# A change to a kernel

A Trainium2 kernel in raw Bass. Each change is traced through the code before it is run; then its result is given, and at the end why.

## The inputs

From the reference program:

~~~python
D_MODEL = 1024
BATCH = 1
SEQ = 512
DEPTH = 1
HG_HEADS = 8
HG_DK = 128
HG_DV = D_MODEL // HG_HEADS
HG_CHUNK = 32
NSA_HEADS = 8
NSA_GROUPS = 2
NSA_REP = NSA_HEADS // NSA_GROUPS
NSA_DK = 128
NSA_DV = 128
CMP_BLOCK = 32
CMP_STRIDE = 16
CMP_HIDDEN = 128
SLC_BLOCK = 64
SLC_TOPK = 16
WINDOW = 512
Q_BLOCK = 64
FORCE_SCORE = 1e4
REL_BUCKETS = 32
REL_MAX_DIST = 128
N_GROUPS = 4
EXP_PER_GROUP = 8
N_EXPERTS = N_GROUPS * EXP_PER_GROUP
TOPK_IN_GROUP = 2
D_EXPERT = D_MODEL // 2
MOE_BLOCK = 128
ALPHA = (2 * DEPTH) ** 0.25
BETA = (8 * DEPTH) ** -0.25
SPLITS = (HG_HEADS * HG_DK, HG_HEADS * HG_DK, HG_HEADS * HG_DV, HG_HEADS * HG_DV,
          NSA_HEADS * NSA_DK,
          NSA_GROUPS * NSA_DK, NSA_GROUPS * NSA_DV,
          NSA_GROUPS * NSA_DK, NSA_GROUPS * NSA_DV,
          NSA_GROUPS * NSA_DK, NSA_GROUPS * NSA_DV,
          3 * NSA_HEADS, D_MODEL, D_MODEL)
D_IN = sum(SPLITS)
ATTN_HEADS = 8
HEAD_DIM = 64
ATTN_WIDTH = ATTN_HEADS * HEAD_DIM
def setup_inputs(seed=0):
    out = dict(first_inputs(seed))
    for name, value in second_inputs(seed + 1).items():
        if name != "x":
            out[name + "_2"] = value
    return out
def setup_inputs(seed=0):
    import zlib
    import numpy as np
    out = dict(_drawn_inputs(seed))
    spreads = {}
    factors = {'b_in': 5.132,
     'hg_lb_logits': 3.791,
     'hg_norm_w': 4.41,
     'cmp_pos_k': 8.0,
     'cmp_w1_k': 3.522,
     'cmp_b1_k': 8.0,
     'cmp_w2_k': 3.661,
     'cmp_pos_v': 5.787,
     'cmp_b1_v': 8.0,
     'rel_bias': 2.907,
     'router_grp_b': 8.0,
     'router_exp_b': 5.01,
     'norm_mix_g_2': 8.0,
     'norm_ffn_g_2': 5.503,
     'norm_final_g_2': 2.893,
     'b_fgate_2': 8.0,
     'b_router_group_2': 8.0,
     'b_router_expert_2': 8.0}
    for name, (base, spread) in spreads.items():
        noise = np.random.default_rng([zlib.crc32(name.encode()), seed]).standard_normal(out[name].shape)
        drawn = base * np.exp(spread * noise) if base else spread * noise
        out[name] = __import__('jax').numpy.asarray(drawn.astype(out[name].dtype))
    for name, factor in factors.items():
        out[name] = (out[name] * factor).astype(out[name].dtype)
    return out
~~~

## The kernel

This version passes the check below. Parts that the changes do not touch are left out, as marked.

~~~python
from contextlib import ExitStack
import concourse.bass as bass
import numpy as np
from concourse import mybir
F32 = mybir.dt.float32
I32 = mybir.dt.int32
U32 = mybir.dt.uint32
ALU = mybir.AluOpType
ACT = mybir.ActivationFunctionType
AX = mybir.AxisListType
P = 128
SEQ = 512
D = 1024
TC = SEQ // P
KC = D // P
HEADS = 8
HG_CHUNK = 32
# ... lines 18 to 31 left out
N_EXP = N_GRP * PER_GRP
SLOTS = 64
PASSES = SEQ // SLOTS
PAIRS = N_EXP // 2
# ... lines 36 to 51 left out
def pack_consts():
# ... lines 53 to 55 left out
    ident = (p == j)
    before = (p < j)
# ... lines 58 to 64 left out
    first = np.broadcast_to(np.arange(N_EXP, 0, -1)[None, :], (P, N_EXP))
# ... lines 66 to 87 left out
    at, out = 0, {}
# ... lines 89 to 92 left out
class Kit:
# ... lines 94 to 99 left out
    def sb(self, ctx, name, shape, dt=F32):
        return ctx.enter_context(self.nc.sbuf_tensor(name, shape, dt))
# ... lines 102 to 108 left out
        if not any(owner is ctx for owner, _ in self.owned):
# ... lines 110 to 132 left out
    def const(self, name, a=0, b=None):
        at, n = self.const_at[name]
        return self.consts[:, at + a:at + (n if b is None else b)]
class RestOfModulation:
    GROUP = 3
    GROUPS = 48 // GROUP
    SLOTS = 3
# ... lines 140 to 191 left out
        self.shift = k.sb(ctx, "ln0_shift", [P, TC])
# ... lines 193 to 198 left out
        self.x_loaded = [k.sem(ctx, f"first_x_loaded{c}") for c in range(TC)]
# ... lines 200 to 202 left out
        self.sig_ready = k.sem(ctx, "first_sig_ready")
# ... lines 204 to 235 left out
        for kc in range(3, KC):
# ... lines 237 to 272 left out
        for kc in range(2):
            turned(kc)
        for kc in range(KC):
# ... lines 276 to 292 left out
        for kc in range(KC):
# ... lines 294 to 319 left out
        for kc in range(KC):
# ... lines 321 to 331 left out
    def __init__(self, k, ctx, tag, count, source, inside=None):
# ... lines 333 to 337 left out
        self.source = source
# ... lines 339 to 343 left out
def persistent(k, ctx):
    k.consts = k.sb(ctx, "consts", [P, k.n_consts])
    k.cols = k.sb(ctx, "cols", [P, k.n_cols])
    k.rows = k.sb(ctx, "rows", [P, k.n_rows])
    k.x = k.sb(ctx, "x", [P, TC, D])
    k.xn_at = k.here()
    k.xn = k.sb(ctx, "xn", [P, TC, D])
    k.hT_at = k.here()
# ... lines 352 to 363 left out
    k.kept_rows = [k.nc.dram_tensor(f"kept_rows{n}", [SEQ, D], F32, kind="Internal").ap() for n in range(2)]
# ... lines 365 to 368 left out
def recurrence(k, gate, squares, first_slices, rest, key_slices, proj):
# ... lines 370 to 372 left out
    with ExitStack() as ctx:
# ... lines 374 to 392 left out
        S = {n: k.sem(ctx, "hg_" + n) for n in names}
        slices = "qfgv"
        S.update({"loaded_" + a: first_slices.loaded[s] for s, a in enumerate(slices)})
        with nc.Block() as block:
# ... lines 397 to 408 left out
            def _(pe):
# ... lines 410 to 451 left out
                def scores_and_updates(n, first):
# ... lines 453 to 462 left out
                    for c in range(TC):
                        for r in range(QC):
                            rows = slice(r * HG_CHUNK, (r + 1) * HG_CHUNK)
# ... lines 466 to 634 left out
class HeadNorm:
    def __init__(self, k, ctx, gate, squares):
        self.k, self.gate, self.squares = k, gate, squares
# ... lines 638 to 652 left out
    def scale(self, act, h):
# ... lines 654 to 680 left out
def key_values(k, kvT, v_tok, gates, k_cmp, v_cmp, rest, ahead, gate, squares, queries, q_projected, pair, send_tables):
# ... lines 682 to 687 left out
    with ExitStack() as ctx:
# ... lines 689 to 707 left out
        S = {n: k.sem(ctx, "kv_" + n) for n in names}
        first_v = [kvT[:, 2 * s:2 * s + 2, :].rearrange("p g t -> p (g t)").rearrange("p (j l) -> p j l", l=SUB) for s in range(2)]
        second_v = [w[s].rearrange("p k j -> p (k j)").rearrange("p (j l) -> p j l", l=SUB) for s in range(2)]
        with nc.Block() as block:
# ... lines 712 to 726 left out
            def _(pool):
                for group in range(rest.SLOTS, rest.GROUPS):
                    pool.wait_ge(rest.second_used, group - rest.SLOTS + 1)
# ... lines 730 to 788 left out
            def _(act):
# ... lines 790 to 807 left out
                act.activation(sig[:], pre[:], ACT.Sigmoid).then_inc(S["sig_ready"], 1)
            @block.vector
            def _(dve):
# ... lines 811 to 844 left out
                dve.wait_ge(S["sig_ready"], 1)
# ... lines 846 to 850 left out
def sparse_attention(k, onT, ahead, gate, squares, rest, pair, hidden, send_next):
# ... lines 852 to 854 left out
    with ExitStack() as ctx:
# ... lines 856 to 865 left out
        S = {n: k.sem(ctx, "at_" + n) for n in names}
# ... lines 867 to 915 left out
        with nc.Block() as block:
# ... lines 917 to 998 left out
            def _(act):
                act.activation(q_bias[:], k.col("b_in", 32, 8), ACT.Copy, scale=ATT_SCALE).then_inc(S["bias_ready"], 1)
                act.wait_ge(S["bias_ready"], 1)
                def keep_q(h, s):
                    act.wait_ge(S["q_projected"], h + 1)
                    act.activation(q[s][:], proj[:, :], ACT.Identity, bias=q_bias[:, bass.ds(h, 1)], scale=ATT_SCALE).then_inc(S["q_kept"], 1)
# ... lines 1005 to 1042 left out
            def _(dve):
# ... lines 1044 to 1066 left out
                def normalized(h, u):
# ... lines 1068 to 1077 left out
                    else:
# ... lines 1079 to 1083 left out
                        dve.tensor_tensor(blk, blk, k.const("cmp_ok"), ALU.mult).then_inc(S["p_ready"], 1)
# ... lines 1085 to 1119 left out
    def __init__(self, src, sums, last=None):
# ... lines 1121 to 1129 left out
def merge_branches(k, ohT, onT, mergedT, hidden, first_slices, memory, weights, begun):
    nc = k.nc
    STEPS = [(jp, s) for jp in range(KC // 2) for s in range(4)]
    with ExitStack() as ctx:
# ... lines 1134 to 1139 left out
        source = (hidden, hidden, Halves(ohT, own[0]), Halves(onT, own[1]))
# ... lines 1141 to 1143 left out
        S = {n: k.sem(ctx, f"mg_{n}") for n in names.split()}
# ... lines 1145 to 1152 left out
        with nc.Block() as block:
# ... lines 1154 to 1164 left out
            def _(pool):
# ... lines 1166 to 1168 left out
                for results in k.results:
                    pool.dma_start(results.rearrange("(r p) d -> p r d", p=P),
                                   zeros[:].unsqueeze(1).broadcast_to([P, 2 * TC, D])).then_inc(zeroed, 16)
# ... lines 1172 to 1221 left out
            def _(dve):
# ... lines 1223 to 1242 left out
                for n, (jp, s) in enumerate(STEPS):
# ... lines 1244 to 1268 left out
                    gate = sig[s - 2]
# ... lines 1270 to 1284 left out
KB = 1024
SLOT = 16 * KB
N_SLOTS = 9
SMALL = 2048
NOWHERE = 4096
class Map:
# ... lines 1291 to 1297 left out
    def at(self, name, offset, shape, dt=F32):
        self.count += 1
        return self.k.nc.alloc_sbuf_tensor_at(f"{name}_{self.count}", shape, dt, offset=offset)
# ... lines 1301 to 1304 left out
    def slot(self, name, s, shape):
# ... lines 1306 to 1316 left out
    def __init__(self, k, ctx, tag, eps, mean_square=False):
# ... lines 1318 to 1325 left out
    def half(self, dve, c, h, source=None):
# ... lines 1327 to 1345 left out
class MixOut:
    def __init__(self, k, ctx, tag, memory, banks, weights, source, gate, plus, residual, affine, scale, shift, w_router, kept_rows, early):
        self.early = early
        self.k, self.weights, self.source = k, weights, source
        self.gate, self.plus, self.residual = gate, plus, residual
        self.affine, self.scale, self.shift, self.w_router = affine, scale, shift, w_router
        self.ps, self.turn_ps, self.logits_ps = banks[0:4], banks[4:6], banks[6]
        self.kept_rows = kept_rows
        at = memory.base
# ... lines 1355 to 1363 left out
        self.S = {n: k.sem(ctx, f"{tag}_{n}") for n in names.split()}
# ... lines 1365 to 1372 left out
    def sync(self, sp):
        if self.affine is not None:
            for row, name in ((self.g, 0), (self.b, 1)):
                sp.dma_start(row[:], self.k.i["norm_rows"][self.affine + name:self.affine + name + 1, :].broadcast_to([P, D])).then_inc(self.rows_loaded, 16)
    def tensor(self, pe):
        k, S = self.k, self.S
        for j in range(KC):
            last = pe.transpose(self.turn_ps[j // 4][:, j % 4 * P:(j % 4 + 1) * P], self.gate[:, j:j + 1].broadcast_to([P, P]), k.const("ident"))
        last.then_inc(S["gain_turned"], 1)
# ... lines 1382 to 1419 left out
        if self.affine is not None:
            self.keep_warm(pe, 4)
            logits(2)
            self.keep_warm(pe, 3)
            turned(3)
            self.keep_warm(pe, 5)
        else:
# ... lines 1427 to 1433 stand in the diff
            pe.matmul(self.ps[0][:, 0:P], ident, ident, start=True, stop=True, skip_group_check=True)
    def scalar(self, act):
        k, S = self.k, self.S
        def kept(c):
            act.wait_ge(S["turned"], c + 1)
            for kc in range(4 if self.shared(c) else KC):
                last = act.activation(k.hT[:, kc, c * P:(c + 1) * P], self.turn_ps[kc // 4][:, kc % 4 * P:(kc % 4 + 1) * P], ACT.Identity,
                                      scale=self.scale[:, kc:kc + 1], bias=self.shift[:, kc:kc + 1])
            last.then_inc(S["kept_low"], 1)
        for c in range(TC):
# ... lines 1444 to 1448 left out
            act.dma_start(self.kept_rows[c * P:(c + 1) * P, :], k.xn[:, c, :]).then_inc(self.stored, 16)
        kept(TC - 1)
    def vector(self, dve):
        k, S, gain = self.k, self.S, self.gain
        dve.wait_ge(S["gain_turned"], 1)
# ... lines 1454 to 1462 left out
        for c in range(TC):
            first, last_norm = self.norms[0], self.norms[-1]
            x = k.x[:, c, :]
            for h in range(2):
# ... lines 1467 to 1469 left out
                dve.tensor_tensor(k.xn[:, c, cut], self.ps[n % 4][:, :], gain[:, cut], ALU.mult).then_inc(S["part_free"], 1)
# ... lines 1471 to 1478 left out
            if self.affine is not None:
# ... lines 1480 to 1489 left out
                dve.tensor_scalar(k.xn[:, c, :], x, last_norm.mv[:, c, 0:1], last_norm.rstd[:, c:c + 1], ALU.subtract, ALU.mult).then_inc(S["scaled"], 1)
            else:
                last_norm.inverse(dve, c)
                dve.tensor_scalar(k.xn[:, c, :], x, last_norm.rstd[:, c:c + 1], None, ALU.mult).then_inc(S["scaled"], 1)
        high(TC - 1)
class Route:
    def __init__(self, k, ctx, tag, memory, logits_ps, count_ps, table_ps, logits_done, bias_row):
        self.k, self.logits_done, self.bias_row = k, logits_done, bias_row
        self.logits_ps, self.count_ps, self.table_ps = logits_ps, count_ps, table_ps
        at = memory.base + 4 * KB
# ... lines 1500 to 1512 left out
        self.chosen = tiles["chosen"][:].rearrange("p (c n) -> p c n", c=TC)
        self.values = tiles["values"][:].rearrange("p (s k n) -> p s k n", s=2 * TC, k=3)
        self.placed = tiles["placed"][:].rearrange("p (s n) -> p s n", n=SLOTS)
# ... lines 1516 to 1518 left out
        self.earlier = k.sb(ctx, f"{tag}_earlier", [P, 2 * TC])
        self.share = k.sb(ctx, f"{tag}_share", [P, 2 * TC])
        self.mostf = k.sb(ctx, f"{tag}_mostf", [P, 1])
        self.most = k.sb(ctx, f"{tag}_most", [P, 1], I32)
# ... lines 1523 to 1529 stand in the diff
        pe.wait_ge(S["chosen_ready"], 1)
        pe.matmul(counts[:, 0:N_EXP], k.const("before"), self.chosen[:, 0, :], start=True, stop=True, skip_group_check=True)
        for b in range(TC):
            later = counts[:, (b + 1) * N_EXP:(TC + 1) * N_EXP].rearrange("p (c n) -> p c n", n=N_EXP)
            pe.matmul(later, k.const("ones"), self.chosen[:, b, :].unsqueeze(1).broadcast_to([P, TC - b, N_EXP]), start=(b == 0), stop=False,
# ... lines 1535 to 1542 stand in the diff
            for e in range(2):
                v = self.values[:, s, 0:2, :].rearrange("p k (m e) -> p e k m", e=2)[:, e]
                last = pe.matmul(self.table_ps[e * SLOTS:(e + 1) * SLOTS, 0:2 * PAIRS].rearrange("p (k m) -> p k m", k=2),
                                 self.placed[:, s, :], v, start=(s == 0), stop=(s == 2 * TC - 1), skip_group_check=True)
        last.then_inc(self.S["rows_placed"], 1)
    def place_shares(self, pe, j):
        pe.wait_ge(self.S["shares_ready"], 1)
        for s in range(2 * TC):
            for e in range(2):
                v = self.values[:, s, 2, :].rearrange("p (m e) -> p e m", e=2)[:, e]
                last = pe.matmul(self.count_ps[e * SLOTS:(e + 1) * SLOTS, (TC + 1) * N_EXP:(TC + 1) * N_EXP + PAIRS],
                                 self.placed[:, s, :], v, start=(s == 0), stop=(s == 2 * TC - 1), skip_group_check=True)
        last.then_inc(self.S["shares_placed"], 1)
    def scalar(self, act):
        S = self.S
        act.wait_ge(S["shifted"], 1)
        act.activation(self.ge[:], self.ge[:], ACT.Exp).then_inc(S["risen"], 1)
        act.wait_ge(S["shifted"], 2)
        act.activation(self.small["d"][:], self.small["d"][:], ACT.Exp).then_inc(S["risen"], 1)
    def vector(self, dve):
        k, S, small, lg, pen, el, goh = self.k, self.S, self.small, self.lg, self.pen, self.el, self.goh
# ... lines 1564 to 1572 left out
            dve.tensor_tensor(out, out, k.const("first", 0, n).unsqueeze(1).broadcast_to([P, TC, n]), ALU.mult)
# ... lines 1574 to 1583 left out
        dve.tensor_tensor(self.ge[:], lg[:, :, 0:N_GRP], per_token(small["gtop"], N_GRP), ALU.subtract).then_inc(S["shifted"], 1)
        dve.tensor_scalar(pen.rearrange("p c (g e) -> p c g e", e=PER_GRP),
                          goh[:].unsqueeze(3).broadcast_to([P, TC, N_GRP, PER_GRP]), 1.0, -NEG, ALU.subtract, ALU.mult)
# ... lines 1587 to 1593 left out
        dve.tensor_tensor(self.chosen, oh[0], oh[1], ALU.add).then_inc(S["chosen_ready"], 1)
        dve.tensor_tensor(small["d"][:], small["m2"][:], small["m1"][:], ALU.subtract).then_inc(S["shifted"], 1)
        for kind, name in ((0, "token"), (1, "target")):
# ... lines 1597 to 1602 stand in the diff
        dve.tensor_reduce(self.earlier[:], self.el2, AX.X, ALU.add)
        dve.drain()
        self.slots(dve, 0)
        self.rows(dve, 0)
        dve.tensor_scalar(self.first_rows[:].rearrange("p k m -> p (k m)"), self.table_ps[:, 0:2 * PAIRS], float(NOWHERE), None, ALU.add).then_inc(self.S["first_rows_ready"], 1)
        dve.tensor_reduce(self.mostf[:], self.count_ps[:, TC * N_EXP:(TC + 1) * N_EXP], AX.X, ALU.max)
        dve.drain()
        dve.tensor_copy(self.most[:], self.mostf[:]).then_inc(S["most_ready"], 1)
        share, d = self.share, small["d"]
        dve.wait_ge(S["risen"], 2)
# ... lines 1613 to 1615 left out
        dve.drain()
        dve.reciprocal(share[:, 0:TC], small["gsum"][:])
        dve.drain()
# ... lines 1619 to 1625 stand in the diff
    def rows(self, dve, j):
        dve.wait_ge(self.S["rows_placed"], j + 1)
        dve.tensor_scalar(self.slot_rows[:].rearrange("p k m -> p (k m)"), self.table_ps[:, 0:2 * PAIRS], float(NOWHERE), None, ALU.add).then_inc(self.S["rows_ready"], 1)
    def shares(self, dve, j):
        dve.wait_ge(self.S["shares_placed"], j + 1)
        dve.tensor_copy(self.slot_share[:], self.count_ps[:, (TC + 1) * N_EXP:(TC + 1) * N_EXP + PAIRS]).then_inc(self.S["share_ready"], 1)
    def next_pass(self, dve, j, stored):
        for s in stored:
            dve.wait_ge(s, j * 16 * (PAIRS // 2))
        dve.tensor_scalar(self.earlier[:], self.earlier[:], -float(SLOTS), None, ALU.add)
# ... lines 1636 to 1639 left out
class Experts:
    def __init__(self, k, ctx, tag, nth, memory, banks, route, F, up_parts, down, source, stored, scale, shift, gate, plus, residual):
        self.residual = residual
        self.k, self.F, self.FC, self.NU, self.route = k, F, F // P, len(up_parts), route
        self.up_v, self.down_v = up_parts, down
        self.source, self.stored, self.scale, self.shift, self.gate, self.plus = source, stored, scale, shift, gate, plus
        self.results = k.results[nth]
        self.kept_pairs = 1
        work = k.hT_at
        self.hg = [memory.at(f"{tag}_hg{b}", work + 4 * b * KB, [P, KC, P]) for b in range(2)]
        self.sig = memory.at(f"{tag}_sig", work + 8 * KB, [P, F])
# ... lines 1651 to 1663 stand in the diff
        self.res_stored = [k.dma_sems[f"{tag}_res_stored{b}"] for b in range(2)]
        def up(m, u):
            return [("up", m, u, h) for h in range(2)]
# ... lines 1667 to 1678 left out
        self.at = {s: i for i, s in enumerate(self.slices)}
# ... lines 1680 to 1690 left out
    def load_pieces(self, sp):
        for q in range(KC // 2):
            if q < KC // 2 - 1:
                sp.wait_ge(self.S["first_read"], q + 1)
            else:
                sp.wait_ge(self.S["up_done0"], 1)
            place, source = self.slice(N_SLOTS + q // 2)
            n = place.shape[2] // 2
            cut = slice(q % 2 * n, (q % 2 + 1) * n)
            sp.dma_start(place[:, :, cut, :], source[:, :, cut, :]).then_inc(self.pieces_loaded[q // 2], 16)
# ... lines 1701 to 1704 left out
    def load(self, sp, i, j):
        what, m, u, e = self.slices[i]
        if i >= N_SLOTS or not isinstance(j, int):
            before, n, part, _ = self.slices[i - N_SLOTS if i >= N_SLOTS else self.final_slice(i)]
            done = self.S["down_done" if before == "down" else f"up_done{part}"]
# ... lines 1710 to 1712 left out
            if i == len(self.slices) - 1:
                for f in range(self.FC):
                    sp.dma_start(self.last_w[:, :, f, :], self.down_v[m, f // 2][:, :, f % 2, :]).then_inc(self.last_loaded[f], 16)
# ... lines 1716 to 1721 stand in the diff
    def over_passes(self, eng, of_pass, more=None, done=None):
        of_pass(0)
        with eng.If(self.busiest(eng) > SLOTS):
# ... lines 1725 to 1744 left out
    def emptied(self, sp, s):
        what, m, u, _ = self.slices[self.final_slice(s)]
        sp.wait_ge(self.S["down_done" if what == "down" else f"up_done{u}"], m + 1)
    def sync(self, sp, begin, added):
        def of_pass(j):
# ... lines 1750 to 1753 left out
            if isinstance(j, int):
                sp.wait_ge(self.S["early_stored"], 1)
# ... lines 1756 to 1758 left out
        def done():
            sp.wait_ge(self.S["all_stored"], 1)
            added.load(sp)
        self.over_passes(sp, of_pass, more, done)
    def gpsimd(self, pool, added):
        S, route = self.S, self.route
        rows = route.slot_rows
        one = self.k.const("ones", 0, 1)
# ... lines 1767 to 1770 left out
        def gather(j, m):
            b = m % 2
            if m >= 2:
                pool.wait_ge(S["x_turned"], j * PAIRS + (m - 1))
# ... lines 1775 to 1781 stand in the diff
            begin(j)
            pool.indirect_dma_start(self.results, bass.IndirectOffsetOnAxis(ap=rows[:, 1, m:m + 1], axis=0), self.res[m % 2][:], None,
                                    bounds_check=2 * SEQ - 1, oob_is_err=False).then_inc(self.res_stored[m % 2], 16)
# ... lines 1785 to 1791 stand in the diff
                    gather(j, m)
                if m >= 4 and not (isinstance(j, int) and m - 4 >= PAIRS - self.kept_pairs):
                    scatter(j, m - 4)
# ... lines 1795 to 1798 left out
            if isinstance(j, int):
                pool.drain().then_inc(S["early_stored"], 1)
# ... lines 1801 to 1803 left out
            for m in range(PAIRS - self.kept_pairs, PAIRS):
                scatter(0, m)
        def done():
# ... lines 1807 to 1812 stand in the diff
            i = self.at[slice]
            if isinstance(j, int) and N_SLOTS <= i < N_SLOTS + 2:
                pe.wait_ge(self.pieces_loaded[i - N_SLOTS], 32)
            else:
# ... lines 1817 to 1837 stand in the diff
                elif not isinstance(j, int):
                    pe.wait_ge(before, j * PAIRS)
            for kc in range(KC):
                if kc % 4 == 0:
                    w = self.up_w[ready(j, "up", m, u, kc // 4)]
                for e in range(2):
                    last = pe.matmul(self.up_ps[u][e * SLOTS:(e + 1) * SLOTS, :], self.hg[m % 2][:, kc, e * SLOTS:(e + 1) * SLOTS],
                                     w[:, e, kc % 4, :], start=(kc == 0), stop=(kc == KC - 1))
                if isinstance(j, int) and m == 0 and u == 0 and kc % 2 and kc < KC - 1:
                    last.then_inc(S["first_read"], 1)
# ... lines 1848 to 1850 left out
        def turn_mid(j, m):
            pe.wait_ge(S["mid_ready"], j * PAIRS + (m + 1))
            if isinstance(j, int) and m == 0:
                pe.wait_ge(self.route.S["first_rows_ready"], 1)
            for f in range(FC):
                last = pe.transpose(self.mid_ps[:, f * P:(f + 1) * P], self.mid[:, f * P:(f + 1) * P], k.const("ident"))
            last.then_inc(S["mid_turned"], 1)
        def down(j, m):
            pe.wait_ge(S["midT_ready"], j * PAIRS + (m + 1))
            if m:
                pe.wait_ge(S["res_ready"], j * PAIRS + m)
            elif not isinstance(j, int):
                pe.wait_ge(S["res_ready"], j * PAIRS)
            for f in range(FC):
# ... lines 1865 to 1871 left out
                for side in range(2):
                    for e in range(2):
                        last = pe.matmul(self.res_ps[side][e * SLOTS:(e + 1) * SLOTS, :], self.midT[:, f, e * SLOTS:(e + 1) * SLOTS],
                                         w[:, e, side * 512:(side + 1) * 512], start=(f == 0), stop=(f == FC - 1))
            last.then_inc(S["down_done"], 1)
        def of_pass(j):
# ... lines 1878 to 1888 stand in the diff
                if isinstance(j, int) and m == PAIRS - 1 and self.NU == 1:
# ... lines 1890 to 1895 stand in the diff
                    turn_rows(j, m + 1)
                if m and not self.done_early(m - 1):
                    down(j, m - 1)
# ... lines 1899 to 1909 left out
                added.tokens(pe, 1, (1,))
            down(j, PAIRS - 1)
        self.then_sums(pe, of_pass, lambda one_pass: added.products(pe, one_pass))
# ... lines 1913 to 1924 stand in the diff
        def of_pass(j):
            modulated(j, 0)
            if isinstance(j, int) and self.residual != 1.0:
                for c in range(TC):
                    act.activation(self.k.x[:, c, :], self.k.x[:, c, :], ACT.Copy, scale=float(self.residual)).then_inc(S["x_scaled"], 1)
            if self.NU == 1:
                modulated(j, 1)
            for m in range(PAIRS):
                act.wait_ge(S["up_done0"], j * PAIRS + (m + 1))
                if m:
                    act.wait_ge(S["mid_ready"], j * PAIRS + m)
                elif not isinstance(j, int):
                    act.wait_ge(S["mid_ready"], j * PAIRS)
                act.activation(self.sig[:], self.up_ps[0][:, 0:F], ACT.Sigmoid).then_inc(S["sig_ready"], 1)
# ... lines 1939 to 1941 left out
    def vector(self, dve, added):
        S, F, FC = self.S, self.F, self.FC
        def gated(j, m):
            dve.wait_ge(S["sig_ready"], j * PAIRS + (m + 1))
            dve.tensor_tensor(self.sig[:], self.sig[:], self.up_ps[0][:, 0:F], ALU.mult).then_inc(S["up_read"], 1)
            dve.drain()
        def finished(j, m):
            dve.wait_ge(S[f"up_done{self.NU - 1}"], j * PAIRS + (m + 1))
            if m:
                dve.wait_ge(S["mid_turned"], j * PAIRS + m)
            elif not isinstance(j, int):
                dve.wait_ge(S["mid_turned"], j * PAIRS)
            other = self.up_ps[1][:, :] if self.NU == 2 else self.up_ps[0][:, F:2 * F]
            dve.tensor_tensor(self.mid[:], self.sig[:], other, ALU.mult).then_inc(S["mid_ready"], 1)
        def keep_mid(j, m):
            dve.wait_ge(S["mid_turned"], j * PAIRS + (m + 1))
            if m:
                dve.wait_ge(S["down_done"], j * PAIRS + m)
            elif not isinstance(j, int):
                dve.wait_ge(S["down_done"], j * PAIRS)
            dve.tensor_copy(self.midT[:].rearrange("p f s -> p (f s)"), self.mid_ps[:, 0:FC * P]).then_inc(S["midT_ready"], 1)
        def weighted(j, m):
            dve.wait_ge(S["down_done"], j * PAIRS + (m + 1))
# ... lines 1965 to 1968 left out
            for side in range(2):
                cut = slice(side * 512, (side + 1) * 512)
                last = dve.scalar_tensor_tensor(out=self.res[m % 2][:, cut], in0=self.res_ps[side][:, :], scalar=self.route.slot_share[:, m:m + 1],
                                                in1=self.gain[:, cut], op0=ALU.mult, op1=ALU.mult)
# ... lines 1973 to 1983 stand in the diff
                dve.drain()
            else:
                self.route.next_pass(dve, j, self.res_stored)
            for m in range(PAIRS):
                if isinstance(j, int) and m == PAIRS - 2:
                    added.place(dve, self.route.first_rows[:, 0, PAIRS - self.kept_pairs:PAIRS])
                if m and not self.done_early(m - 1):
                    keep_mid(j, m - 1)
                gated(j, m)
# ... lines 1993 to 1998 stand in the diff
                    keep_mid(j, m)
                    weighted(j, m)
# ... lines 2001 to 2005 left out
        def sums(one_pass):
# ... lines 2007 to 2010 left out
            dve.drain().then_inc(S["last_ready"], 1)
# ... lines 2012 to 2014 left out
class AddOut:
    def __init__(self, k, ctx, tag, memory, banks, experts, residual, affine, scale=None, shift=None, store=None, following=None):
        self.k, self.experts, self.residual, self.affine, self.following = k, experts, residual, affine, following
        self.scale, self.shift, self.store, self.ps = scale, shift, store, banks
        self.y_place, self.rows_place = (0, 6) if store is None else (3, 5)
        y, rows = (memory.ring + place * SLOT for place in (self.y_place, self.rows_place))
        self.y = [memory.at(f"{tag}_y{c}", y + 8 * c * KB, [P, 2, D]) for c in range(TC)]
        self.rows = [memory.at(f"{tag}_row{n}", rows if n else experts.route.over, [P, D]) for n in range(2 if store is None else 1)]
# ... lines 2023 to 2032 left out
        self.rows_loaded = [k.sem(ctx, f"{tag}_row_loaded{n}") for n in range(len(self.rows))]
        self.tokens_loaded = k.sem(ctx, f"{tag}_tokens_loaded")
        names = "eps_set summed later_summed added read x_ready square_ready dev_ready rstd_ready scaled turned0 turned1 kept stored"
        self.S = {n: k.sem(ctx, f"{tag}_{n}") for n in names.split()}
    def load_tokens(self, sp):
# ... lines 2038 to 2044 stand in the diff
        for c in range(TC):
            if emptied is not None and c % 2 == 0:
                emptied(sp, self.y_place + c // 2)
            sp.dma_start(self.y[c][:], view[c]).then_inc(self.loaded[c], 16)
            if c == 1:
                if emptied is not None:
                    emptied(sp, self.rows_place)
                if len(self.rows) > 1:
# ... lines 2053 to 2084 left out
    def sync(self, sp, send_next):
        k, S = self.k, self.S
        if send_next is not None:
            sp.wait_ge(self.experts.S["last_ready"], 1)
# ... lines 2089 to 2100 left out
    def add(self, pe, c, stationary, moving, start=False, stop=False, halves=(0, 1)):
# ... lines 2102 to 2104 left out
    def tokens(self, pe, c, halves=(0, 1)):
        E = self.experts.S
        if self.residual != 1.0:
            pe.wait_ge(E["x_scaled"], TC)
        if c == 0:
            pe.wait_ge(E["hg_ready"], PAIRS)
        elif c == 1 and self.store is not None:
            pe.wait_ge(self.experts.route.S["share_ready"], 1)
        elif c == 1:
            pe.wait_ge(E["up_read"], PAIRS)
            if 1 in halves:
                pe.wait_ge(E["mid_ready"], PAIRS)
        elif c == 2:
            pe.wait_ge(E["midT_ready"], PAIRS)
            pe.wait_ge(self.experts.route.S["share_ready"], 1)
        else:
            pe.wait_ge(E["last_ready"], 1)
        self.add(pe, c, self.k.const("ident"), self.k.x[:, c, :], start=True, halves=halves)
    def products(self, pe, one_pass):
        k, S, res = self.k, self.S, self.experts.res
        last_ready = self.experts.S["last_ready"]
        ident = k.const("ident")
        def add(c, stationary, moving, start=False, stop=False):
            return self.add(pe, c, stationary, moving, start, stop)
        if not one_pass:
            pe.wait_ge(last_ready, 1)
        def rows(c, n, **flags):
# ... lines 2132 to 2136 left out
        pe.wait_ge(last_ready, 1)
        for c in range(TC):
            if c == 3:
                self.tokens(pe, c)
            if self.store is not None:
                rows(c, 0, stop=True).then_inc(S["added"], 1)
# ... lines 2143 to 2148 left out
            for h in range(2):
                self.add(pe, c, ident, self.y[c][:, 1, :], stop=True, halves=(h,)).then_inc(S["added"], 1)
    def tensor(self, pe):
        k, S = self.k, self.S
        ident = k.const("ident")
# ... lines 2154 to 2174 left out
    def scalar(self, act):
        k, S = self.k, self.S
# ... lines 2177 to 2183 left out
        def scaled(c):
            act.wait_ge(S["rstd_ready"], c + 1)
            act.activation(k.xn[:, c, :], k.x[:, c, :], ACT.Copy, scale=self.rstd[:, c:c + 1]).then_inc(S["scaled"], 1)
        act.activation(self.dev[:, 0:1], self.eps[:, 0:1], ACT.Sqrt)
        act.drain()
        for c in range(TC):
# ... lines 2190 to 2198 left out
            act.activation(self.dev[:, c:c + 1], self.square[:, c:c + 1], ACT.Sqrt, scale=1.0 / D, bias=self.eps[:, 0:1]).then_inc(S["dev_ready"], 1)
# ... lines 2200 to 2202 left out
    def vector(self, dve):
        k, S = self.k, self.S
# ... lines 2205 to 2240 left out
        for c in range(TC):
# ... lines 2242 to 2257 left out
            dve.scalar_tensor_tensor(out=x, in0=x, scalar=norm.rstd[:, c:c + 1], in1=self.rows[1][:], op0=ALU.mult, op1=ALU.add).then_inc(S["x_ready"], 1)
# ... lines 2259 to 2261 left out
def half_end(k, tag, nth, memory, weights, source, mix, affine, router, F, up_parts, down, ffn, add, send_next, begun):
    nc = k.nc
    with ExitStack() as ctx:
        bank = begun + k.banks(ctx, f"{tag}_ps", 8 - len(begun))
        gate, plus, residual = mix
        scale, shift, ffn_gate, ffn_plus = ffn
# ... lines 2268 to 2270 left out
        route = Route(k, ctx, f"{tag}_route", memory, bank[6], bank[7], bank[4], out.S["logits_done"], bias_row)
        experts = Experts(k, ctx, tag, nth, memory, bank, route, F, up_parts, down, k.kept_rows[nth], out.stored, scale, shift,
# ... lines 2273 to 2275 left out
        with nc.Block() as block:
            @block.sync
            def _(sp):
# ... lines 2279 to 2282 left out
                for i in range(N_SLOTS - 3, N_SLOTS):
                    experts.load(sp, i, 0)
                added.load_row(sp, 0)
                experts.load_pieces(sp)
                experts.sync(sp, N_SLOTS + 2, added)
                added.sync(sp, send_next)
            @block.gpsimd
            def _(pool):
                pool.memset(added.eps[:], 1e-6).then_inc(added.S["eps_set"], 1)
                experts.gpsimd(pool, added)
# ... lines 2293 to 2298 stand in the diff
            @block.scalar
            def _(act):
                out.scalar(act)
                route.scalar(act)
                experts.scalar(act)
                added.scalar(act)
            @block.vector
            def _(dve):
                out.vector(dve)
                route.vector(dve)
                experts.vector(dve, added)
# ... lines 2310 to 2322 left out
        at = memory.mixed + SLOT
# ... lines 2324 to 2330 left out
        for kc in range(first, end):
# ... lines 2332 to 2348 left out
def project_second(k, qk, v_tok, u, w_pool, diff, catT, first_slices, psv):
# ... lines 2350 to 2352 left out
    with ExitStack() as ctx:
# ... lines 2354 to 2368 left out
        S = {n: k.sem(ctx, "p2_" + n) for n in names}
# ... lines 2370 to 2376 left out
        with nc.Block() as block:
# ... lines 2378 to 2399 left out
            def _(pe):
# ... lines 2401 to 2420 left out
                pe.matmul(psf[0:HEADS, :], k.const("quarter"), parts, start=True, stop=True).then_inc(S["f_projected"], 1)
# ... lines 2422 to 2447 left out
            def _(act):
# ... lines 2449 to 2457 left out
                act.activation(mag[:], mag[:], ACT.Exp, scale=-1.0).then_inc(S["exp_ready"], 1)
# ... lines 2459 to 2463 left out
                for n, pair in enumerate(STEPS):
                    for sem, part, half, cut in (("p2_done", a, 0, slice(0, 256)), ("c22_kept", u3, 1, slice(256, 512)),
# ... lines 2466 to 2470 left out
                        else:
                            for head in range(2):
                                scale = (q_half if j < 4 else k.const("half"))[:, head:head + 1]
# ... lines 2474 to 2480 left out
            def _(dve):
# ... lines 2482 to 2532 left out
                dve.tensor_scalar(q_half[:], k.const("half"), DH2 ** -0.5, None, ALU.mult).then_inc(S["half_ready"], 1)
# ... lines 2534 to 2546 left out
                dve.tensor_tensor_scan(F[:], k.const("ones", 0, 1)[0:HEADS, :].broadcast_to([HEADS, SEQ]), logf[:], 0.0, ALU.mult, ALU.add).then_inc(S["F_ready"], 1)
# ... lines 2548 to 2574 left out
        S = {n: k.sem(ctx, "fa_" + n) for n in names}
# ... lines 2576 to 2676 left out
        memory = Map(k)
# ... lines 2678 to 2709 left out
def arrange(x, c, ada_w, ada_b, w_in, b_in, hg_lb_logits, hg_norm_w, cmp_pos_k, cmp_w1_k, cmp_b1_k, cmp_w2_k,
# ... lines 2711 to 2717 left out
    at = dict(hq=0, hf=1024, hv=2048, hg=3072, nq=4096, kc=5120, vc=5376, ks=5632, vs=5888, kw=6144, vw=6400,
              gate=6656, mgh=6680, mgn=7704)
    def chunks(w, a, n):
        return w[:, a:a + n * P].reshape(KC, P, n, P).transpose(2, 1, 0, 3)
    def by_row(w):
        n, rows, m = w.shape
        return w.reshape(n, rows // P, P, m).transpose(0, 2, 1, 3)
    def by_half(w, n_halves):
        n, rows, m = w.shape
# ... lines 2727 to 2743 left out
    out = dict(
        consts=np.concatenate([a for _, a in pack_consts()], 1),
        cols=np.concatenate([_columns(vectors[n]) for n, _ in pack_columns()], 1),
        rows=np.concatenate([f(v).reshape(-1) for n, _ in pack_rows() for v in short[n]]),
# ... lines 2748 to 2781 left out
~~~

## The check

Each version is built for the chip and then run in the instruction-level simulator with its race detector on. The run must end, and the outputs must be finite and agree with the reference within bounds. A version can fail by a data race, a semaphore race, a deadlock, NaN or inf, wrong values, a read of memory that it has not written, or a refusal by the build. The simulator fills memory that was never written with NaN and refuses most reads of bytes that still belong to an earlier tile.

## Change 1, to the kernel above

~~~diff
--- before.py
+++ after.py
@@ -1427,7 +1427,7 @@
             turned(3)
             logits(2)
         logits(3)
-        self.keep_warm(pe, 22)
+        self.keep_warm(pe, 14)
     def keep_warm(self, pe, n):
         ident = self.k.const("ident")
         for _ in range(n):
@@ -1523,7 +1523,9 @@
         self.slot_rows = k.sb(ctx, f"{tag}_slot_rows", [P, 2, PAIRS], U32)
         self.slot_share = k.sb(ctx, f"{tag}_slot_share", [P, PAIRS])
         self.first_rows = k.sb(ctx, f"{tag}_first_rows", [P, 2, PAIRS])
-        names = "shifted risen chosen_ready counted most_ready placed_ready shares_ready rows_placed shares_placed rows_ready first_rows_ready share_ready"
+        self.place0 = k.sb(ctx, f"{tag}_place0", [P, TC, 2])
+        self.first_onehot = memory.at(f"{tag}_first_onehot", k.hT_at + 14 * KB, [P, TC, 2, SLOTS])
+        names = "shifted risen first_placed chosen_ready counted most_ready placed_ready shares_ready rows_placed shares_placed rows_ready first_rows_ready share_ready"
         self.S = {n: k.sem(ctx, f"{tag}_{n}") for n in names.split()}
     def tensor(self, pe):
         k, S, counts = self.k, self.S, self.count_ps
@@ -1535,8 +1537,6 @@
                       skip_group_check=True)
         pe.matmul(counts[:, N_EXP:TC * N_EXP], k.const("before"), self.chosen[:, 1:TC, :].rearrange("p c n -> p (c n)"), start=False, stop=True,
                   skip_group_check=True).then_inc(S["counted"], 1)
-        self.place_rows(pe, 0)
-        self.place_shares(pe, 0)
     def place_rows(self, pe, j):
         pe.wait_ge(self.S["placed_ready"], j + 1)
         for s in range(2 * TC):
@@ -1597,6 +1597,13 @@
             dve.tensor_tensor(self.values[:, :, kind, :], self.ohs, k.const(name).unsqueeze(2).broadcast_to([P, 2 * TC, N_EXP]), ALU.mult)
         dve.wait_ge(S["counted"], 1)
         counts = self.count_ps[:, 0:TC * N_EXP].rearrange("p (c n) -> p c n", n=N_EXP)
+        dve.scalar_tensor_tensor(out=self.place0[:], in0=self.chosen[:, :, 0:2], scalar=-float(SEQ), in1=counts[:, :, 0:2], op0=ALU.mult, op1=ALU.add)
+        dve.drain()
+        slot = k.const("slot").unsqueeze(1).broadcast_to([P, 2, SLOTS])
+        for c in range(TC):
+            last = dve.scalar_tensor_tensor(out=self.first_onehot[:, c, :, :], in0=slot, scalar=-float(SEQ),
+                                            in1=self.place0[:, c, :].unsqueeze(2).broadcast_to([P, 2, SLOTS]), op0=ALU.add, op1=ALU.is_equal)
+        last.then_inc(S["first_placed"], 1)
         for s in range(2):
             dve.tensor_tensor(self.el2[:, s * TC:(s + 1) * TC, :], oh[s], counts, ALU.mult)
         dve.drain()
@@ -1619,7 +1626,6 @@
         dve.tensor_tensor(share[:, TC:2 * TC], share[:, 0:TC], d[:], ALU.mult)
         dve.drain()
         dve.tensor_tensor(self.values[:, :, 2, :], self.ohs, share[:].unsqueeze(2).broadcast_to([P, 2 * TC, N_EXP]), ALU.mult).then_inc(S["shares_ready"], 1)
-        self.shares(dve, 0)
     def slots(self, dve, j):
         dve.tensor_tensor(self.placed, self.earlier[:].unsqueeze(2).broadcast_to([P, 2 * TC, SLOTS]),
                           self.k.const("slot").unsqueeze(1).broadcast_to([P, 2 * TC, SLOTS]), ALU.is_equal).then_inc(self.S["placed_ready"], 1)
@@ -1651,13 +1657,14 @@
         self.mid = memory.at(f"{tag}_mid", work + 8 * KB + 4 * F, [P, F])
         self.midT = memory.at(f"{tag}_midT", work + 8 * KB + 8 * F, [P, self.FC, P])
         self.xg = [memory.at(f"{tag}_xg{b}", k.xn_at + 4 * b * KB, [P, D]) for b in range(2)]
+        self.second_xg = memory.at(f"{tag}_second_xg", work + 4 * KB, [P, D])
         self.res = [memory.at(f"{tag}_res{b}", k.xn_at + (8 + 4 * b) * KB, [P, D]) for b in range(2)]
         self.gain = memory.at(f"{tag}_gain", memory.base, [P, D])
         self.x_ps, self.up_ps, self.mid_ps, self.res_ps = banks[0:2], banks[2:4], banks[4], banks[5:7]
         self.up_w = [memory.slot(f"{tag}_up{s}", s, [P, 2, KC // 2, 512]) for s in range(N_SLOTS)]
         self.down_w = [memory.slot(f"{tag}_down{s}", s, [P, 2, 2, D]) for s in range(N_SLOTS)]
         self.loaded = [k.sem(ctx, f"{tag}_loaded{s}") for s in range(N_SLOTS)]
-        names = ("gain_turned x_turned first_hg_ready x_scaled hg_ready first_read up_done0 up_done1 sig_ready up_read mid_ready mid_turned midT_ready down_done res_ready early_stored all_stored last_ready")
+        names = ("gain_turned x_turned first_turned x_scaled hg_ready first_read up_done0 up_done1 sig_ready up_read mid_ready mid_turned midT_ready down_done res_ready early_stored all_stored last_ready")
         self.S = {n: k.sem(ctx, f"{tag}_{n}") for n in names.split()}
         self.spare = k.sb(ctx, f"{tag}_spare", [P, 1])
         self.x_loaded = [k.dma_sems[f"{tag}_x_loaded{b}"] for b in range(2)]
@@ -1716,6 +1723,8 @@
         else:
             place, source = self.slice(i)
             sp.dma_start(place[:], source).then_inc(self.loaded[s], 16)
+    def rows_of(self, j, m):
+        return self.second_xg if isinstance(j, int) and m == 1 else self.xg[m % 2]
     def busiest(self, eng):
         eng.wait_ge(self.route.S["most_ready"], 1)
         return eng.value_load(self.route.most[0:1, 0:1], min_val=0, max_val=SEQ)
@@ -1775,7 +1784,7 @@
             elif not isinstance(j, int):
                 pool.wait_ge(S["x_turned"], j * PAIRS)
             begin(j)
-            pool.indirect_dma_start(self.xg[b][:], None, self.source, bass.IndirectOffsetOnAxis(ap=rows[:, 0, m:m + 1], axis=0),
+            pool.indirect_dma_start(self.rows_of(j, m)[:], None, self.source, bass.IndirectOffsetOnAxis(ap=rows[:, 0, m:m + 1], axis=0),
                                     bounds_check=SEQ - 1, oob_is_err=False).then_inc(self.x_loaded[b], 16)
         def scatter(j, m):
             pool.wait_ge(S["res_ready"], j * PAIRS + (m + 1))
@@ -1785,7 +1794,7 @@
         def of_pass(j):
             pool.wait_ge(route.S["rows_ready"], j + 1)
             begin(j)
-            for m in range(2):
+            for m in range(1 if isinstance(j, int) else 0, 2):
                 gather(j, m)
             for m in range(2, PAIRS + 4):
                 if m < PAIRS:
@@ -1807,6 +1816,11 @@
             pool.drain().then_inc(S["all_stored"], 1)
         pool.wait_ge(self.stored, 16 * TC)
         self.then_sums(pool, of_pass, lambda one_pass: added.later_sums(pool, one_pass), more, done)
+    def turn_gain(self, pe):
+        pe.wait_ge(self.route.S["shifted"], 1)
+        for n in range(KC):
+            last = pe.transpose(self.res_ps[n // 4][:, n % 4 * P:(n % 4 + 1) * P], self.gate[:, n:n + 1].broadcast_to([P, P]), self.k.const("ident"))
+        last.then_inc(self.S["gain_turned"], 1)
     def tensor(self, pe, added):
         k, S, FC = self.k, self.S, self.FC
         def ready(j, *slice):
@@ -1817,21 +1831,26 @@
                 pe.wait_ge(self.loaded[i % N_SLOTS], self.times(i, j))
             return i % N_SLOTS
         def turn_rows(j, m):
-            pe.wait_ge(self.x_loaded[m % 2], j * 16 * (PAIRS // 2) + 16 * (m // 2 + 1))
+            pe.wait_ge(self.x_loaded[m % 2], j * 16 * (PAIRS // 2) + 16 * (m // 2 + m % 2))
             if m:
                 pe.wait_ge(S["hg_ready"], j * PAIRS + m)
-                if isinstance(j, int) and m == 1:
-                    pe.wait_ge(S["first_hg_ready"], 1)
             elif not isinstance(j, int):
                 pe.wait_ge(S["hg_ready"], j * PAIRS)
             for kc in range(KC):
-                last = pe.transpose(self.x_ps[kc // 4][:, kc % 4 * P:(kc % 4 + 1) * P], self.xg[m % 2][:, kc * P:(kc + 1) * P], k.const("ident"))
+                last = pe.transpose(self.x_ps[kc // 4][:, kc % 4 * P:(kc % 4 + 1) * P], self.rows_of(j, m)[:, kc * P:(kc + 1) * P], k.const("ident"))
             last.then_inc(S["x_turned"], 1)
+        def first_rows():
+            pe.wait_ge(self.route.S["first_placed"], 1)
+            for kc in range(KC):
+                for c in range(TC):
+                    last = pe.matmul(self.x_ps[kc // 4][:, kc % 4 * P:(kc % 4 + 1) * P], k.xn[:, c, kc * P:(kc + 1) * P],
+                                     self.route.first_onehot[:, c].rearrange("p e s -> p (e s)"), start=(c == 0), stop=(c == TC - 1), skip_group_check=True)
+                last.then_inc(S["first_turned" if kc < KC - 1 else "x_turned"], 1)
+                if kc == 3:
+                    self.route.place_rows(pe, 0)
         def up(j, m, u, within=None):
             if u == 0:
                 pe.wait_ge(S["hg_ready"], j * PAIRS + (m + 1))
-                if isinstance(j, int) and m == 0:
-                    pe.wait_ge(S["first_hg_ready"], 1)
                 before = S["up_read"] if self.NU == 2 else S["mid_ready"]
                 if m:
                     pe.wait_ge(before, j * PAIRS + m)
@@ -1878,11 +1897,9 @@
             if not isinstance(j, int):
                 self.route.place_rows(pe, j)
                 self.route.place_shares(pe, j)
-            turn_rows(j, 0)
-            if isinstance(j, int):
-                for n in range(KC):
-                    last = pe.transpose(self.res_ps[n // 4][:, n % 4 * P:(n % 4 + 1) * P], self.gate[:, n:n + 1].broadcast_to([P, P]), k.const("ident"))
-                last.then_inc(S["gain_turned"], 1)
+                turn_rows(j, 0)
+            else:
+                first_rows()
             for m in range(PAIRS):
                 early = m == 0 and self.NU == 1
                 within = (lambda: turn_rows(j, 1)) if early else None
@@ -1890,6 +1907,8 @@
                     added.tokens(pe, 0)
                     within = lambda: added.tokens(pe, 1)
                 up(j, m, 0, within)
+                if isinstance(j, int) and m == 0:
+                    self.route.place_shares(pe, 0)
                 if m and not self.done_early(m - 1):
                     turn_mid(j, m - 1)
                 if m + 1 < PAIRS and not early:
@@ -1913,12 +1932,16 @@
     def scalar(self, act):
         S, F, last_up = self.S, self.F, self.S[f"up_done{self.NU - 1}"]
         def modulated(j, m):
-            act.wait_ge(S["x_turned"], j * PAIRS + (m + 1))
+            first = isinstance(j, int) and m == 0
+            if not first:
+                act.wait_ge(S["x_turned"], j * PAIRS + (m + 1))
             if m >= 2:
                 act.wait_ge(last_up, j * PAIRS + (m - 1))
             elif not isinstance(j, int):
                 act.wait_ge(last_up, j * PAIRS)
-            for kc in range(4 if isinstance(j, int) and m == 0 else KC):
+            for kc in range(KC):
+                if first:
+                    act.wait_ge(S["first_turned" if kc < KC - 1 else "x_turned"], kc + 1 if kc < KC - 1 else 1)
                 last = act.activation(self.hg[m % 2][:, kc, :], self.x_ps[kc // 4][:, kc % 4 * P:(kc % 4 + 1) * P], ACT.Identity,
                                       scale=self.scale[:, kc:kc + 1], bias=self.shift[:, kc:kc + 1])
             last.then_inc(S["hg_ready"], 1)
@@ -1973,11 +1996,6 @@
             last.then_inc(S["res_ready"], 1)
         def of_pass(j):
             if isinstance(j, int):
-                dve.wait_ge(S["x_turned"], 1)
-                for kc in range(4, KC):
-                    last = dve.tensor_scalar(self.hg[0][:, kc, :], self.x_ps[1][:, (kc - 4) * P:(kc - 3) * P],
-                                             self.scale[:, kc:kc + 1], self.shift[:, kc:kc + 1], ALU.mult, ALU.add)
-                last.then_inc(S["first_hg_ready"], 1)
                 dve.wait_ge(S["gain_turned"], 1)
                 for h in range(2):
                     dve.tensor_scalar(self.gain[:, h * 512:(h + 1) * 512], self.res_ps[h][:, :], float(self.plus), None, ALU.add)
@@ -1993,6 +2011,8 @@
                 if m and self.NU == 2:
                     weighted(j, m - 1)
                 finished(j, m)
+                if isinstance(j, int) and m == 0:
+                    self.route.shares(dve, 0)
                 if m and self.NU == 1 and not self.done_early(m - 1):
                     weighted(j, m - 1)
                 if self.done_early(m):
@@ -2038,7 +2058,7 @@
         sp.dma_start(self.onehot[-1][:], self.k.i["tokens"].partition_broadcast(P)).then_inc(self.tokens_loaded, 16)
     def load_row(self, sp, n):
         if n == 0:
-            sp.wait_ge(self.experts.route.S["share_ready"], 1)
+            sp.wait_ge(self.experts.route.S["shares_ready"], 1)
         sp.dma_start(self.rows[n][:], self.k.i["norm_rows"][self.affine + n:self.affine + n + 1, :].broadcast_to([P, D])).then_inc(self.rows_loaded[n], 16)
     def load(self, sp, emptied=None):
         view = self.experts.results.rearrange("(s c p) d -> c p s d", s=2, p=P)
@@ -2293,6 +2313,7 @@
             @block.tensor
             def _(pe):
                 out.tensor(pe)
+                experts.turn_gain(pe)
                 route.tensor(pe)
                 experts.tensor(pe, added)
                 added.tensor(pe)
~~~

### Trace

1. Hunks in order.
- `keep_warm(pe, 22)` becomes 14: dummy matmuls into `ps[0]`, bank 0.
- Route gains `place0`, `first_onehot` at `k.hT_at + 14 * KB` (4·2·64·4 = 2048 B), and semaphore `first_placed`.
- `route.tensor` loses `place_rows(pe, 0)` and `place_shares(pe, 0)`.
- `route.vector` writes `place0` and `first_onehot` from `counts` (bank 7), and loses `self.shares(dve, 0)`.
- Experts gains `second_xg` at `work + 4 * KB`; `first_hg_ready` is replaced by `first_turned`; `rows_of` is added.
- gpsimd: pair 0 of pass 0 is not gathered; pair 1 goes to `second_xg`.
- `turn_gain` is added: transposes into `res_ps` (banks 5, 6) after `shifted` 1.
- tensor: `turn_rows` counts change, and `first_rows` writes `x_ps` (banks 0, 1) from `k.xn` and calls `place_rows(pe, 0)` after kc 3. `place_shares(pe, 0)` follows `up(0, 0)`.
- scalar: `modulated(0, 0)` waits per kc and does all eight. vector: the `hg[0]` half goes; `shares(dve, 0)` follows `finished(0, 0)`.
- `load_row(0)` waits `shares_ready`. The tensor block calls `experts.turn_gain(pe)`.

2. Keep-warm: fewer dummy writes by PE alone. Nothing waits on them.

3. Does the one-hot select the right tokens? `place0 = chosen * -512 + counts`; the test is `slot - 512 == place0`. Chosen = 1 gives slot == count. Chosen = 0 needs slot == count + 512, out of reach of 64 slots. The same `slot` constant is compared with `earlier`, a sum of counts, so the numbering agrees. Experts 0 and 1 are pair 0. Only one operand is PSUM, and the shapes are [P,4,2] and [P,2,64]. `dve.drain()` stands between `place0` and its reader. `chosen` was finished before `counted`, which the DVE waits for.

4. Do the new places overlap live bytes? With F = 512, `sig` is 8–10 KB, `mid` 10–12, `midT` 12–14, and the one-hot 14–16, inside hT's 16 KB. Its old bytes are hT kc 7, read by the logits matmuls, which precede `counted` on PE. The DVE write follows the `counted` wait. Where `added`'s own one-hots lie is left out, so nothing is claimed there.

5. `second_xg` is the 4 KB of `hg[1]`. The gather follows `rows_ready`, after the logits. PE reads it in `turn_rows(0, 1)`, then increments `x_turned` to 2; ACT waits `x_turned` ≥ 2 before writing `hg[1]`. Rows skipped by the bounds check hold finite hT values. Closed by that wait.

6. `k.xn` as matmul input: the four chunks coincide with `xg[0]`, `xg[1]`, `res[0]`, `res[1]`. Gather m = 2 waits `x_turned` ≥ 1, incremented after kc 7, c 3; m = 3 waits ≥ 2. `res[0]` is written after `down_done` 1, which PE reaches later. The row stores also read xn: `down(0, 0)` follows `turn_rows(0, 1)`, which waits `x_loaded[1]` ≥ 16, whose gather follows `pool.wait_ge(self.stored, 16 * TC)`. Ordered.

7. Gather counts. Buffer 0 in pass 0 gets m = 2, 4, ...: the wait for m = 2 is 16·(1+0) = 16, for m = 14 it is 112, matching seven gathers. Buffer 1: m = 1 gives 16, m = 15 gives 128. Pass 1, m = 0: 128 + 0, the eighth gather; m = 1: 128 + 16. All exact.

8. `turn_gain` writes banks 5 and 6. `shifted` 1 comes after the DVE uses `lg`; the copy from `logits_ps` is in left-out lines. Bank 5 was last read for the hT copies, which precede the logits. The DVE reads `res_ps` after `gain_turned`; `down(0, 0)` waits `midT_ready` 1, later on the DVE. No cycle: `shifted` precedes `chosen_ready`.

9. Could the moved shares deadlock? PE: `first_rows`, with `place_rows` waiting `placed_ready` 1, which the DVE gives right after `first_placed`. Then `up(0, 0)`, then `place_shares`, waiting `shares_ready`, given by `route.vector` before any expert work. The DVE waits `shares_placed` after `finished(0, 0)`. SP's `load_row(0)` precedes `load_pieces`; had it kept `share_ready` it would have stood behind `up` work, but `shares_ready` comes from the DVE alone. Later passes still need `values` and `placed`, so they cannot be what the row overwrites. No cycle appears.

10. Bank 7: `place_shares` writes after `shares_ready`, later than the DVE's `mostf` read. Bank 4: `place_rows` writes before the DVE's `rows`; `turn_mid` waits `first_rows_ready`. Clean.

11. Banks 0 and 1 in `first_rows`. PE for kc = 0: four matmuls into `x_ps[0][:, 0:128]`, the first with start and the last with stop, then `first_turned` = 1. It goes at once to kc = 1 with four matmuls into `x_ps[0][:, 128:256]`, with no wait between. ACT executes `act.wait_ge(S["first_turned"...], kc + 1)` with kc = 0, value 1, and reads `self.x_ps[0][:, 0:128]`. What holds PE's kc = 1 write away from ACT's kc = 0 read? The only PE wait in the loop is `placed_ready` after kc 3. Both cover all 128 partitions of bank 0. Columns differ, but the Trainium skill's PSUM page says that a TensorE write and a ScalarE read of one bank and quadrant at once raise PSUM_COLLISION, disjoint columns included, and asks for guards by bank.

12. Middle and last trips: at kc = 2, ACT reads columns 256:384 while kc = 3 writes 384:512 of bank 0. At kc = 4, in bank 1, ACT may read 0:128 while PE writes 128:256, and so on to kc = 7, whose own read follows `x_turned`. The old code had ACT on `x_ps[0]` and the DVE on `x_ps[1]`, both after the whole turn's `x_turned`, so neither met a PE write. The has_written bits are harmless: each group is finished before the next start clears the bank.

13. Weighing: arithmetic, gather counts, aliases and the wait chain hold on the printed lines. The one unordered pair is PE writing the next 128 columns of a bank while ACT reads the previous ones, on every run of the first pass. It needs no rare data. The forecast is a data race of the bank-conflict kind, first met at `x_ps[0]`, kc 0 against kc 1. The remaining doubt is whether the detector judges by bank or by bytes; by bytes alone the version would be expected to hold.

Verdict before the run: it fails with a data race (chance of passing: 40 in 100).

### Result

The version failed with a data race.

~~~text
PsumBankConflict: PSUM bank conflict (core 0): Activation READ(mix_begun0) and the earlier PE WRITE(mix_begun0) both use PSUM bank 0, partitions 0-31, and nothing orders them: the earlier instruction is PE instruction #2212 and engine Activation is only synchronized with PE instructions through #2203.
Prior Instruction I-5909 :  PE Matmult out=[dt.float32@mix_begun0_set+384:[[512, 128], [1, 128]]] in=[dt.float32@moe1_route_first_onehot_22_4785_set:[[512, 128], [1, 128]], dt.float32@xn_set+384:[[4096, 128], [1, 128]]] start_tensor_calc=True stop_tensor_calc=False tile_size=(128, 128) tile_position=(0, 0) 
Current Instruction I-8640 : ACT Activation wait:S[moe1_first_turned]>=1 out=[dt.float32@moe1_hg0_23_4786_set:[[1024, 128], [1, 128]]] in=[dt.float32@mix_begun0_set:[[512, 128], [1, 128]], dt.float32@mod_set+8:[[80, 128], [1, 1]], dt.float32@scale_ffn_set:[[8, 128], [1, 1]], 0] func=ActivationFunctionType.Identity 
~~~

## Trying a fix

Step 11 found this fault. PE #2212, writing `xn_set+384` into bank 0 from column 384, is kc = 3; ACT read columns 0:128 after `first_turned` >= 1, which covers PE only through #2203. Each bank needs its four column groups finished before ACT reads it.

~~~diff
--- before.py
+++ after.py
@@ -1846,5 +1846,6 @@
                     last = pe.matmul(self.x_ps[kc // 4][:, kc % 4 * P:(kc % 4 + 1) * P], k.xn[:, c, kc * P:(kc + 1) * P],
                                      self.route.first_onehot[:, c].rearrange("p e s -> p (e s)"), start=(c == 0), stop=(c == TC - 1), skip_group_check=True)
-                last.then_inc(S["first_turned" if kc < KC - 1 else "x_turned"], 1)
+                if kc % 4 == 3:
+                    last.then_inc(S["first_turned" if kc < KC - 1 else "x_turned"], 1)
                 if kc == 3:
                     self.route.place_rows(pe, 0)
@@ -1941,6 +1942,6 @@
                 act.wait_ge(last_up, j * PAIRS)
             for kc in range(KC):
-                if first:
-                    act.wait_ge(S["first_turned" if kc < KC - 1 else "x_turned"], kc + 1 if kc < KC - 1 else 1)
+                if first and kc % 4 == 0:
+                    act.wait_ge(S["x_turned" if kc else "first_turned"], 1)
                 last = act.activation(self.hg[m % 2][:, kc, :], self.x_ps[kc // 4][:, kc % 4 * P:(kc % 4 + 1) * P], ACT.Identity,
                                       scale=self.scale[:, kc:kc + 1], bias=self.shift[:, kc:kc + 1])
~~~

ACT reads bank 0 after kc 3 while PE writes banks 4 and 1, then reads bank 1 after kc 7. PE's next write to bank 0 waits for `hg_ready` 1, which ends all eight reads. `first_turned` is raised once and `x_turned` still once, so the counts hold and no cycle is added. The remaining risk is a second fault, hidden so far, in the moved shares, the row load or a left-out overlap. Chance of passing: 82 in 100.

The patched version passed the check.

The pass confirms that ordering by bank is enough in `first_rows`; the patched version was not run on a chip. It cures the fault. It gives up the reads inside a bank that PE is still filling, and keeps ACT on bank 0 while PE fills bank 1. "writing `xn_set+384` into bank 0" is wrong: that is an input, and the output is `mix_begun0_set+384`. The printed lines show no second place to mend.

## Why change 1 failed

The PSUM page of the Trainium skill decides the case: different engines are ordered by bank and quadrant, not by address. Before the change, ACT and the DVE both waited for `x_turned`, raised after all eight transposes, so PE had left both banks. A chip would be harmed where the accesses overlap in time: the page reports status 1004 and mostly wrong reads. No chip run is shown.

The trace in hindsight. Steps 11 and 12 decided it, and they hold.

Too narrow, step 13: "The one unordered pair is PE writing the next 128 columns". Within bank 0, the kc 0 read is unordered against the writes of kc 1, 2 and 3, and the message names the first matmul of kc 3, not kc 1.

False details, step 9: "`shares_ready` comes from the DVE alone" and "before any expert work". The DVE raises it, but only after it has waited for `risen` 2 from ACT and, in `self.rows(dve, 0)`, for `rows_placed` 1, which PE raises inside `first_rows`. PE gets there without waiting for `shares_ready`, so these waits form no cycle.

The doubt whether the detector judges "by bank or by bytes" is settled: by bank and partitions (the message names bank 0, partitions 0-31), not by bytes.

Recounted and sound: the gather waits of 16, 112, 128 and 144, and the 14 to 16 KB place.

Step 8 rests on left-out reads of `logits_ps`, and step 9 infers what the row at `route.over` overlaps. The pass of the patched version raised no objection to either.

To carry over. When one wait for a whole PSUM fill is split into finer signals so that another engine can read early, check that the producer has left that bank in the quadrants read, not just those columns, before each signalled read.
